# A change to a kernel

A Trainium2 kernel in raw Bass. Each change is traced through the code before it is run; then its result is given, and at the end why.

## The inputs

From the reference program:

~~~python
D_MODEL = 1024
BATCH = 1
SEQ = 512
DEPTH = 2
DEC_BATCH = 8
DEC_SEQ = 1
PAST_LEN = 4096
PAGE_SIZE = 128
N_EVEN = (DEPTH + 1) // 2
N_ODD = DEPTH // 2
CHUNK = 64
CONV_W = 4
EPS = 1e-6
DN_HEADS = 4
DN_DK = 128
DN_DV = 128
DN_QK = DN_HEADS * DN_DK
DN_V = DN_HEADS * DN_DV
DN_CONV_DIM = 2 * DN_QK + DN_V
SSM_HEADS = 8
SSM_P = 64
SSM_INNER = SSM_HEADS * SSM_P
SSM_GROUPS = 2
SSM_N = 128
SSM_CONV_DIM = SSM_INNER + 2 * SSM_GROUPS * SSM_N
MIX_EVEN = DN_V + SSM_INNER
IN_EVEN = DN_CONV_DIM + 2 * DN_HEADS + DN_V + SSM_INNER + SSM_CONV_DIM + SSM_HEADS
GLA_HEADS = 4
GLA_DK = 128
GLA_DV = 256
GLA_K = GLA_HEADS * GLA_DK
GLA_V = GLA_HEADS * GLA_DV
GLA_LR = 16
GLA_NORMALIZER = 16.0
IN_ODD = 2 * GLA_K + 2 * GLA_V + GLA_LR
PEER_HEADS = 8
PEER_DQ = 256
PEER_NKEYS = 128
PEER_TOPK = 16
PEER_N = PEER_NKEYS * PEER_NKEYS
PEER_BLOCK = 256
kernel_name = "hybrid_gdn_ssd_gla_peer_step"
~~~

The reference program's inputs, by name, type and shape:

~~~text
x_prompt: float32 [1, 512, 1024]
x_sample: float32 [8, 1, 1024]
state_dn_conv: float32 [1, 8, 3, 1536]
state_dn: float32 [1, 8, 4, 128, 128]
state_ssm_conv: float32 [1, 8, 3, 1024]
state_ssm: float32 [1, 8, 8, 64, 128]
state_gla: float32 [1, 8, 4, 128, 256]
ln_mix: float32 [2, 1024]
ln_ffn: float32 [2, 1024]
ln_final: float32 [1024]
w_in_even: float32 [1, 1024, 3600]
w_out_even: float32 [1, 1024, 1024]
dn_conv_w: float32 [1, 4, 1536]
dn_a_log: float32 [1, 4]
dn_dt_bias: float32 [1, 4]
dn_norm_w: float32 [1, 128]
ssm_conv_w: float32 [1, 4, 1024]
ssm_conv_b: float32 [1, 1024]
ssm_a_log: float32 [1, 8]
ssm_dt_bias: float32 [1, 8]
ssm_d: float32 [1, 8]
ssm_norm_w: float32 [1, 512]
w_in_odd: float32 [1, 1024, 3088]
gla_w_gate2: float32 [1, 16, 512]
gla_b_gate: float32 [1, 512]
gla_norm_w: float32 [1, 256]
w_out_odd: float32 [1, 1024, 1024]
peer_w_q: float32 [2, 1024, 2048]
peer_keys1: float32 [2, 8, 128, 128]
peer_keys2: float32 [2, 8, 128, 128]
peer_u: float32 [2, 16384, 1024]
peer_v: float32 [2, 16384, 1024]
~~~

## The kernel

This version passes the check below. Parts that the changes do not touch are left out, as marked.

~~~python
import concourse.bass as bass
from concourse import mybir
from contextlib import ExitStack
P = 128
D = 1024
KD = D // P
NP_TOK = 512
NS_TOK = 8
T = 520
EPS = 1e-6
NKEY = 128
TOPK = 16
PH = 8
NEXP = NKEY * NKEY
NPICK = PH * TOPK
RING = 7
SMALL = 8
DIAGS = 4
WSLOTS = 3
STEPS = 138
LEVELS = 7
GC = 32
BIG = 1e30
IDENT, ONES, CAUSAL, STRICT, LEVEL0 = 0, 1, 2, 3, 4
GLAMASK = LEVEL0 + LEVELS
NMASK = GLAMASK + 1
NLOADS = 11
GEMMS = [("even_in", 28), ("even_out", 8), ("query0", 16), ("odd_in", 24), ("odd_out", 8), ("query1", 16)]
BLOCKS = dict(GEMMS)
BASE = {name: sum(b for _, b in GEMMS[:k]) for k, (name, _) in enumerate(GEMMS)}
NBLOCKS = sum(BLOCKS.values())
S = 4
PAIR_AT = (0, 256)
PAIR_N = (256, 264)
MAXN = 264
TILE_AT = (0, 128, 256, 384, 512)
ROWS = (P, P, P, P, NS_TOK)
ORDER = [(name, p) for names in (("even_in", "even_out", "query0"), ("odd_in", "odd_out", "query1"))
         for p in range(2) for name in names]
FIRST_BLOCK = {k: sum(BLOCKS[n] for n, _ in ORDER[:i]) for i, k in enumerate(ORDER)}
UNITS = [(L, t) for L in range(2) for t in (0, 1, S, 2, 3)]
COUNT = [NS_TOK if t == S else NPICK for _, t in UNITS]
FIRST = [sum(COUNT[:u]) for u in range(len(UNITS) + 1)]
HSLOT = (0, 1, 0, 1, 2)
BEFORE = {u: [v for v in range(u) if HSLOT[UNITS[v][1]] == HSLOT[UNITS[u][1]]][-1:] for u in range(len(UNITS))}
END = 1 << 30
EVEN_B, ODD_A, ODD_B = 0, 260, 521
RATE = 6
TOPK_AT = [(-1, 1, -1), (0, 5, 127), (209, 6, 255), (237, 6, 263), (264, 5, 391),
           (423, 3, 519), (521, 5, 647), (723, 6, 775), (751, 6, 783), (785, 3, 911)]
def even_slot(p, off):
    return min(EVEN_B + off, FIRST[2] - 1) if p else -1
def odd_slot(p, off):
    return min(ODD_B + off, FIRST[7] - 1) if p else min(ODD_A + off, FIRST[5] - 1)
def topk_slot(u, off):
    at, _, limit = TOPK_AT[u]
    return -1 if u == 0 else min(at + off, limit)
def step_off(u, i):
    return 5 + i // TOPK_AT[u][1]
def done_off(j):
    return (KD * j + KD - 1) // RATE
E_NORM, E_IN, E_GATE, E_L2, E_SCAN, E_SCAN_LEN = 0, 8, 46, 52, 56, 37
E_SAMPLE, E_MIX, E_OUT, E_QUERY = 130, 162, 169, 186
O_NORM, O_IN, O_GK, O_SCAN, O_SCAN_LEN = 0, 13, 46, 54, 18
O_SAMPLE = 90
O_MIX, O_OUT, O_QUERY = (91, 130), (99, 138), (116, 155)
class Strand:
    def __init__(self, work):
        self.work = work
        self.slot = next(work, END)
    def upto(self, now):
        while self.slot <= now:
            self.slot = next(self.work, END)
def build_program(nc, io):
    f32, u32 = mybir.dt.float32, mybir.dt.uint32
    ALU = mybir.AluOpType
    ACT = mybir.ActivationFunctionType
    X = mybir.AxisListType.X
    with ExitStack() as ctx:
        def sb(name, shape, dt=f32):
            return ctx.enter_context(nc.sbuf_tensor(name, shape, dt))
        sems = {}
        def sem(name):
            if name not in sems:
                sems[name] = ctx.enter_context(nc.semaphore(name))
            return sems[name]
# ... lines 87 to 90 left out
        iota = sb("iota", [P, TOPK])
        oneh = sb("oneh", [P, NS_TOK * NS_TOK])
        eps = sb("eps", [P, 4])
        conv_w = sb("conv_w", [P, 20, 4])
# ... lines 95 to 101 left out
        ps = ctx.enter_context(nc.psum_tensor("ps", [P, 8, 512], f32))
        ident = masks[:, IDENT, :]
        ones = masks[:, ONES, :]
        causal = masks[:, CAUSAL, :]
        def mask4(k):
            return masks[:, k:k + 1, :].to_broadcast([P, 4, P])
        def bank4(bank):
            return ps[:, bank, :].rearrange("p (h i) -> p h i", h=4)
        ring = sb("ring", [P, RING, 2 * D])
        htok = sb("htok", [P, 3, D])
        otok = sb("otok", [P, D])
        diag = sb("diag", [P, DIAGS, P])
        picked = sb("picked", [P, 2, NPICK], u32)
        gates = sb("gates", [P, 2, NPICK])
        ids = sb("ids", [P, 2, NPICK])
        tail_gate = sb("tail_gate", [P, NS_TOK])
        tail_pick = sb("tail_pick", [P, NS_TOK], u32)
        pre = sb("pre", [P, SMALL])
        act_v = sb("act_v", [P, SMALL])
        gated = sb("gated", [P, SMALL])
        hT = sb("hT", [P, KD, MAXN])
        state = sb("state", [P, 1024])
# ... lines 124 to 126 left out
        KEEP = 8912
        keep = sb("keep", [P, KEEP])
        SCRATCH = 11400
        scratch = sb("scratch", [P, SCRATCH])
        class Region:
            def __init__(self, of, size, at=0):
                self.of, self.at, self.end = of, at, size
            def take(self, *shape, dt=f32):
# ... lines 135 to 140 left out
                if dt != f32:
                    v = v.bitcast(dt)
                if len(shape) == 2:
                    v = v.rearrange("p (a b) -> p a b", a=shape[0])
                if len(shape) == 3:
# ... lines 146 to 227 left out
        FINAL = ((0, 256, 7, 792), (256, 128, 9, 916), (384, 136, 10, END - 1))
        def norm_no(k, p):
            return 8 + p if k == 4 else 4 * (k // 2) + 2 * p + k % 2
        def norm_cols(k, p):
            return FINAL[p][0:2] if k == 4 else (PAIR_AT[p], PAIR_N[p])
        def norm_slot(k, p):
            if k == 4:
                return lambda off: FINAL[p][3] + off if p < 2 else END - 1
            if k < 2:
                base = E_NORM if k == 0 else E_OUT
                return lambda off: even_slot(p, base + off)
            base = O_NORM if k == 2 else O_OUT[p]
            return lambda off: odd_slot(p, base + off)
        def square_off(k, c):
            return c if k % 2 == 0 else done_off(c) + 1
        def even_scan(n):
            return lambda off: even_slot(n // 2, E_SCAN + E_SCAN_LEN * (n % 2) + off)
        def odd_scan(n):
            return lambda off: odd_slot(n // 2, O_SCAN + O_SCAN_LEN * (n % 2) + off)
        block = ctx.enter_context(nc.Block())
        @block.sync
        def _(sp):
            n = 0
            for dst, src in ((masks[:, :, :], io["masks"]), (xT[:, :, :], io["xT"]), (ln[:, :, :], io["ln"]),
# ... lines 252 to 255 left out
                             (a_log[:, :], io["a_log"].to_broadcast([P, 12]))):
                sp.dma_start(dst, src).then_inc(sem("params"), 16)
                n += 1
            assert n == NLOADS
# ... lines 260 to 267 left out
        def _(pool):
            LAG = RING
            def even(p):
                def at(off):
                    return even_slot(p, off + LAG)
# ... lines 273 to 280 left out
                for n in (2 * p, 2 * p + 1):
                    slot = even_scan(n)
                    for l in range(1, LEVELS):
                        yield -1 if not p else slot(8 + 2 * (l - 1) + LAG)
                        pool.wait_ge(sem("n_ready"), n + 1)
                        if 6 * n + l > 4:
# ... lines 287 to 309 left out
                def at(off):
                    return odd_slot(p, off + LAG)
# ... lines 312 to 330 left out
                yield at(O_QUERY[p])
                pool.wait_ge(sem("h_ready"), norm_no(3, p) + 1)
                pool.dma_start(keys, io["keys"][1]).then_inc(sem("keys_loaded"), 16)
            def mixers():
                for layer in (even, odd):
                    for p in range(2):
                        yield from layer(p)
                for p in range(3):
                    yield norm_slot(4, p)(20 + LAG)
                    pool.wait_ge(sem("h_ready"), norm_no(4, p) + 1)
                    c0, n = norm_cols(4, p)
                    pool.dma_start(io["o_y"][:, :, c0:c0 + n], y_out[p]).then_inc(sem("y_stored"), 16)
            pool.iota(iota[:, :], pattern=[[1, TOPK]], base=0, channel_multiplier=0,
                      allow_small_or_imprecise_dtypes=True).then_inc(sem("iota_ready"), 1)
            front = Strand(mixers())
            front.upto(-1)
            for u, (L, t) in enumerate(UNITS):
                if t == S:
                    pool.wait_ge(sem("tail_chosen"), L + 1)
                else:
                    pool.wait_ge(sem("chosen"), u + 1)
                for k in range(COUNT[u]):
                    g = FIRST[u] + k
                    index = tail_pick[:, k:k + 1] if t == S else picked[:, HSLOT[t], k:k + 1]
                    if g >= RING:
                        pool.wait_ge(sem("v_done"), g - RING + 1)
                    pool.indirect_dma_start(
                        out=ring[:, g % RING, :], out_offset=None, in_=io["uv"][L],
                        in_offset=bass.IndirectOffsetOnAxis(ap=index, axis=0)).then_inc(sem(f"uv_loaded{g % RING}"), 16)
                    front.upto(g)
            front.upto(END - 1)
            pool.wait_ge(sem("conv_stored"), 32)
            pool.wait_ge(sem("even_stored"), 64)
            pool.wait_ge(sem("gla_stored"), 16)
            pool.wait_ge(sem("gla_chunk_stored0"), 32)
            pool.wait_ge(sem("gla_chunk_stored1"), 32)
            pool.wait_ge(sem("y_stored"), 48)
        @block.tensor
        def _(pe):
            def mm(out, lhsT, rhs, start=True, stop=True):
                return pe.matmul(out, lhsT, rhs, start=start, stop=stop)
            def norm(k, p):
                n = norm_cols(k, p)[1]
                yield norm_slot(k, p)(square_off(k, KD - 1) + 1)
                pe.wait_ge(sem("squares_added"), (norm_no(k, p) + 1) * KD)
                mm(ps[:, 2, 0:n], ones, nacc[:, 0:n]).then_inc(sem("ssq_ready"), 1)
            def gemm(name, p, slot, off, norm):
                n = PAIR_N[p]
                yield slot(p, off)
                pe.wait_ge(sem("h_ready") if norm is not None else sem("mix_ready"),
                           norm_no(norm, p) + 1 if norm is not None else 2 * (name == "odd_out") + p + 1)
                for j in range(BLOCKS[name]):
                    b = FIRST_BLOCK[name, p] + j
# ... lines 384 to 392 left out
            def scan_even(n):
                slot = even_scan(n)
                at = 128 * (n % 2)
                def col(b):
                    return conv[:, b, at:at + P]
# ... lines 398 to 408 left out
                for h in range(4):
                    last = mm(ps[:, 6, h * P:(h + 1) * P], beta[:, n, h:h + 1].to_broadcast([P, P]), ident)
                last.then_inc(sem("rows_ready"), 1)
                yield slot(6)
# ... lines 413 to 422 left out
                for h in range(4):
                    last = pe.transpose(ps[:, 3, h * P:(h + 1) * P], col(4 + h), ident)
                last.then_inc(sem("kk_ready"), 1)
                yield slot(9)
                pe.wait_ge(sem("p0_ready"), n + 1)
                for h in range(4):
                    last = pe.transpose(ps[:, 7, h * P:(h + 1) * P], pmat[:, h, :], ident)
                last.then_inc(sem("x0_ready"), 1)
                yield slot(10)
                for h in range(4):
                    last = pe.transpose(ps[:, 4, h * P:(h + 1) * P], col(8 + h), ident)
                last.then_inc(sem("kk_ready"), 1)
                for l in range(1, LEVELS):
# ... lines 436 to 448 left out
                    if l == 2:
                        for j in range(2):
                            mm(ps[:, 5, j * P:(j + 1) * P], col(16 + j), col(18 + j))
                        for j in range(2):
                            pe.transpose(ps[:, 5, 256 + j * P:256 + (j + 1) * P], col(16 + j), ident)
                    if l == 3:
                        for b in range(4):
                            last = pe.transpose(ps[:, 6, b * P:(b + 1) * P], col(12 + b), ident)
                        last.then_inc(sem("ssm_mm"), 1)
                    if l < LEVELS - 1:
# ... lines 459 to 495 left out
            ROW_BANK = (2, 3, 6, 7)
            def sample_even():
                def slot(off):
                    return even_slot(1, E_SAMPLE + off)
# ... lines 500 to 632 left out
                def slot(off):
                    return odd_slot(1, O_SAMPLE + off)
# ... lines 635 to 659 left out
            def odd(p):
# ... lines 661 to 689 left out
                last.then_inc(sem("sums_ready"), 1)
                yield from gemm("odd_out", p, odd_slot, O_OUT[p], None)
                yield from norm(3, p)
                yield from gemm("query1", p, odd_slot, O_QUERY[p], 3)
            def mixers():
                pe.wait_ge(sem("params"), 16 * NLOADS)
                for layer in (even, odd):
                    for p in range(2):
                        yield from layer(p)
                for p in range(3):
                    yield from norm(4, p)
            def choice():
                for u, (L, t) in enumerate(UNITS):
                    rows, p = ROWS[t], t >= 2
                    at = TILE_AT[t] - PAIR_AT[p]
# ... lines 705 to 710 left out
                    if t == 3:
                        pe.wait_ge(sem("dotted"), FIRST[u - 1])
                    for k in range(2 * PH):
                        if k % 4 == 0:
# ... lines 715 to 719 left out
                    for c in range(KD):
                        last = pe.transpose(ps[0:rows, 4 + c // 4, (c % 4) * P:(c % 4 + 1) * P], hT[:, c, at:at + rows], ident)
                    last.then_inc(sem("htok_mm"), 1)
                    if t == S:
# ... lines 724 to 726 left out
                        for side in range(2):
                            last = pe.transpose(ps[:, 7, side * NS_TOK:(side + 1) * NS_TOK], ids[0:NS_TOK, side, :],
                                                ident[0:NS_TOK, 0:NS_TOK])
                        last.then_inc(sem("tail_mm"), 1)
            def spread(L, b):
                if b >= 2:
                    pe.wait_ge(sem("dotted"), FIRST[5 * L + 2] + b - 1)
                for h in range(2):
                    last = mm(ps[:, 4 + 2 * (b % 2) + h, :], ident[0:NS_TOK, b:b + 1].to_broadcast([NS_TOK, P]),
                              htok[0:NS_TOK, 2, 512 * h:512 * h + 512])
                last.then_inc(sem("spread"), 1)
            front, choose = Strand(mixers()), Strand(choice())
            front.upto(-1)
            choose.upto(-1)
            for u, (L, t) in enumerate(UNITS):
                if t == S:
                    pe.wait_ge(sem("tail_chosen"), L + 1)
                    pe.wait_ge(sem("htok_ready"), u + 2)
                    spread(L, 0)
                    spread(L, 1)
                if u:
                    pe.wait_ge(sem("added"), u)
                for k in range(COUNT[u]):
                    g = FIRST[u] + k
                    pe.wait_ge(sem("weighed"), g + 1)
                    for h in range(2):
                        if t == S:
                            out, weight = ps[0:NS_TOK, h, :], diag[:, g % DIAGS, 0:NS_TOK]
                        else:
                            out, weight = ps[:, h, :], diag[:, g % DIAGS, :]
                        last = mm(out, weight, ring[:, g % RING, D + 512 * h:D + 512 * h + 512], k == 0, k == COUNT[u] - 1)
                    last.then_inc(sem("v_done"), 1)
                    if t == S and k + 2 < NS_TOK:
                        spread(L, k + 2)
                    front.upto(g)
                    choose.upto(g)
                pe.wait_ge(sem("otok_ready"), u + 1)
                rows = ROWS[t]
                for c in range(KD):
                    out = ps[:, 0, c * rows:(c + 1) * rows] if t == S else ps[:, c // 4, (c % 4) * P:(c % 4 + 1) * P]
                    last = pe.transpose(out, otok[0:rows, c * P:(c + 1) * P], ident[0:rows, 0:rows])
                last.then_inc(sem("out_mm"), 1)
            front.upto(END - 1)
        @block.scalar
        def _(act):
            def f(out, in_, func, **k):
                return act.activation(out, in_, func, **k)
            def square(k, p, c):
                c0, n = norm_cols(k, p)
                q = norm_no(k, p)
                if k == 4:
                    act.wait_ge(sem("added"), FINAL[p][2])
                elif k % 2:
                    act.wait_ge(sem("gemm_free"), FIRST_BLOCK[("even_out", "odd_out")[k // 2], p] + c + 1)
                elif k:
                    act.wait_ge(sem("added"), (2, 5)[p])
                if q * KD + c > 1:
                    act.wait_ge(sem("squares_added"), q * KD + c - 1)
                f(nsq[:, c % 2, 0:n], xT[:, c, c0:c0 + n], ACT.Square).then_inc(sem("squares_ready"), 1)
            def root(k, p):
                n = norm_cols(k, p)[1]
                act.wait_ge(sem("ssq_ready"), norm_no(k, p) + 1)
                f(nrt[:, 0:n], ps[:, 2, 0:n], ACT.Sqrt, scale=1.0 / D, bias=eps[:, 0:1]).then_inc(sem("root_ready"), 1)
            def norm(k, p):
                slot = norm_slot(k, p)
                for c in range(KD):
                    yield slot(square_off(k, c))
                    square(k, p, c)
                yield slot(square_off(k, KD - 1) + 2)
                root(k, p)
            def copy(name, p, j, dst):
                b = FIRST_BLOCK[name, p] + j
                act.wait_ge(sem("gemm_done"), b + 1)
                f(dst, ps[:, 2 + b % 2, 0:PAIR_N[p]], ACT.Copy).then_inc(sem("gemm_free"), 1)
            def query_copies(L, p, slot, off):
                for j in range(2 * PH):
                    yield slot(p, off + done_off(j) + 1)
                    if p and j == 0:
                        for name, count in ((("even_stored", 64),), (("gla_chunk_stored0", 32), ("gla_chunk_stored1", 32)))[L]:
                            act.wait_ge(sem(name), count)
                    copy(f"query{L}", p, j, query[:, j, 0:PAIR_N[p]])
            def roots(count, out, in_, scale, e):
                act.wait_ge(sem("sums_ready"), count)
                f(out, in_, ACT.Sqrt, scale=scale, bias=eps[:, e:e + 1]).then_inc(sem("roots_ready"), 1)
            def scan_even(n):
                slot = even_scan(n)
# ... lines 813 to 817 left out
                for l in range(1, LEVELS):
                    yield slot(12 + 3 * (l - 1))
                    act.wait_ge(sem("vt_mm"), 6 * n + l)
                    f(vt, bank4(2), ACT.Copy).then_inc(sem("vt_ready"), 1)
                yield slot(29)
                act.wait_ge(sem("wt_mm"), n + 1)
                f(wt, bank4(7), ACT.Copy, scale=-1.0).then_inc(sem("wt_ready"), 1)
                yield slot(30)
                act.wait_ge(sem("vn_mm"), n + 1)
                f(vn, bank4(2), ACT.Copy).then_inc(sem("vn_ready"), 1)
            def even(p):
                n = PAIR_N[p]
                yield from norm(0, p)
                for j in range(28):
# ... lines 832 to 836 left out
                    else:
                        copy("even_in", p, j, gz[:, j - 20, 0:n])
                    if j % 4 == 1 and 4 < j < 24:
                        i = j // 4 - 1
                        act.wait_ge(sem("conv_done"), 20 * p + 4 * i + 4)
# ... lines 842 to 862 left out
                act.wait_ge(sem("gates_abs"), p + 1)
                f(g_abs[:, r], g_abs[:, r], ACT.Exp, scale=-1.0).then_inc(sem("gates_exp"), 1)
                if p == 0:
                    f(neg_a, a_log[:, :], ACT.Exp)
# ... lines 867 to 888 left out
            def scan_odd(n):
                slot = odd_scan(n)
                yield slot(1)
                act.wait_ge(sem("dm_ready"), n + 1)
                f(e_q, dm, ACT.Exp)
                f(e_k, dm, ACT.Exp, scale=-1.0)
                f(e_b, bt, ACT.Exp)
                f(dl, dl, ACT.Exp).then_inc(sem("exps_ready"), 1)
                yield slot(3)
                act.wait_ge(sem("v_mm"), n + 1)
                f(vtok, ps[:, 3:5, :].rearrange("p b (v i) -> p (b v) i", v=4), ACT.Copy).then_inc(sem("vtok_ready"), 1)
            def odd(p):
                n = PAIR_N[p]
# ... lines 902 to 907 left out
                act.wait_ge(sem("glr_ones"), p + 1)
                f(glrT[0:16, 0:n], ps[0:16, 4, 0:n], ACT.Copy).then_inc(sem("glr_ready"), 1)
                yield odd_slot(p, O_GK + 4)
                act.wait_ge(sem("gk_abs"), p + 1)
                f(gk2, gk2, ACT.Exp, scale=-1.0).then_inc(sem("act_gk"), 1)
                if p:
                    f(sm_a2, sm_a2, ACT.Exp, scale=-1.0).then_inc(sem("act_gk"), 1)
                act.wait_ge(sem("act_gk"), (1, 4)[p])
                f(gk2, gk2, ACT.Ln, bias=eps[:, 2:3]).then_inc(sem("act_gk"), 1)
                if p:
                    f(sm_a2, sm_a2, ACT.Ln, bias=eps[:, 2:3]).then_inc(sem("act_gk"), 1)
                    yield odd_slot(p, O_GK + 5)
                    act.wait_ge(sem("sm_gk"), 1)
                    f(sm_a, sm_a, ACT.Exp, scale=1.0 / 16).then_inc(sem("sm_alpha"), 1)
                for i in range(2):
                    yield from scan_odd(2 * p + i)
# ... lines 924 to 937 left out
            def mixers():
                act.wait_ge(sem("params"), 16 * NLOADS)
                act.wait_ge(sem("eps_ready"), 1)
                for layer in (even, odd):
                    for p in range(2):
                        yield from layer(p)
                for p in range(3):
                    yield from norm(4, p)
            def choice():
                for u, (L, t) in enumerate(UNITS):
                    rows = ROWS[t]
                    yield topk_slot(u, 4)
                    act.wait_ge(sem("score_mm"), u + 1)
                    if u:
                        act.wait_ge(sem("chosen"), u)
                    f(score[0:rows].rearrange("p (b k) i -> p b (k i)", b=4), ps[0:rows, 4:8, :], ACT.Copy)\
                        .then_inc(sem("score_ready"), 1)
                    yield topk_slot(u, 6)
                    act.wait_ge(sem("htok_mm"), u + 1)
                    for v in BEFORE[u]:
                        act.wait_ge(sem("dotted"), FIRST[v + 1])
                    f(htok[0:rows, HSLOT[t], :].rearrange("p (b i) -> p b i", b=2), ps[0:rows, 4:6, :], ACT.Copy)\
                        .then_inc(sem("htok_ready"), 1)
                    yield topk_slot(u, step_off(u, 122))
                    act.wait_ge(sem("best_diff"), u + 1)
                    f(diff[0:rows], diff[0:rows], ACT.Exp).then_inc(sem("best_exp"), 1)
            front, choose = Strand(mixers()), Strand(choice())
            front.upto(-1)
            choose.upto(-1)
            for u, (L, t) in enumerate(UNITS):
                for k in range(COUNT[u]):
                    g = FIRST[u] + k
                    s = g % SMALL
                    act.wait_ge(sem("dotted"), g + 1)
                    f(act_v[:, s:s + 1], pre[:, s:s + 1], ACT.Gelu_apprx_tanh).then_inc(sem("gelu_done"), 1)
                    act.wait_ge(sem("gelu_done"), g + 1)
                    gate = tail_gate[:, k:k + 1] if t == S else gates[:, HSLOT[t], k:k + 1]
                    f(gated[:, s:s + 1], act_v[:, s:s + 1], ACT.Copy, scale=gate).then_inc(sem("gated"), 1)
                    act.wait_ge(sem("gated"), g + 1)
                    if g >= DIAGS:
                        act.wait_ge(sem("v_done"), g - DIAGS + 1)
                    if t == S:
                        dst, src = diag[:, g % DIAGS, 0:NS_TOK], oneh[:, k * NS_TOK:(k + 1) * NS_TOK]
                    else:
                        dst, src = diag[:, g % DIAGS, :], ident
                    f(dst, src, ACT.Copy, scale=gated[:, s:s + 1]).then_inc(sem("weighed"), 1)
                    front.upto(g)
                    choose.upto(g)
                act.wait_ge(sem("v_done"), FIRST[u + 1])
                if u:
                    act.wait_ge(sem("out_mm"), u)
                rows = ROWS[t]
                f(otok[0:rows].rearrange("p (b i) -> p b i", b=2), ps[0:rows, 0:2, :], ACT.Copy).then_inc(sem("otok_ready"), 1)
            front.upto(END - 1)
        @block.vector
        def _(dve):
            tt, stt, tsc, cp = dve.tensor_tensor, dve.scalar_tensor_tensor, dve.tensor_scalar, dve.tensor_copy
            SUB, ADD, MUL = ALU.subtract, ALU.add, ALU.mult
            scale = float(P) ** -0.5
            def signal(name):
                dve.drain()
                dve.sem_inc(sem(name), 1)
            def bc(v, n):
                return v.rearrange("p (k a) -> p k a", a=1).to_broadcast([P, v.shape[1], n])
            def at_end(v):
                return v[:, :, P - 1:P]
            def add_square(k, p, c):
                n = norm_cols(k, p)[1]
                dve.drain()
                dve.wait_ge(sem("squares_ready"), norm_no(k, p) * KD + c + 1)
                if c == 0:
                    cp(nacc[:, 0:n], nsq[:, 0, 0:n]).then_inc(sem("squares_added"), 1)
                else:
                    tt(nacc[:, 0:n], nacc[:, 0:n], nsq[:, c % 2, 0:n], ADD).then_inc(sem("squares_added"), 1)
            def scale_rows(k, p):
                c0, n = norm_cols(k, p)
# ... lines 1014 to 1016 left out
                dve.wait_ge(sem("root_ready"), norm_no(k, p) + 1)
                if k == 0 and p or k == 2:
                    dve.wait_ge(sem("htok_mm"), (2, None, 5, 7)[k + p - (k == 0)] if k else 2)
                dve.reciprocal(nrt[:, 0:n], nrt[:, 0:n])
                dve.drain()
                out = y_out[p] if k == 4 else hT
                for c in range(KD):
                    if c == 4:
                        yield slot(off + 1)
                    last = stt(out[:, c, 0:n], xT[:, c, c0:c0 + n], ln[:, k, c:c + 1], nrt[:, 0:n], MUL, MUL)
                last.then_inc(sem("h_ready"), 1)
            def norm(k, p):
                slot = norm_slot(k, p)
                for c in range(KD):
                    yield slot(square_off(k, c) + 1)
                    add_square(k, p, c)
                yield from scale_rows(k, p)
            def residual(name, p, k):
                c0, n = PAIR_AT[p], PAIR_N[p]
                slot = norm_slot(k, p)
                for j in range(KD):
# ... lines 1038 to 1040 left out
                    x = xT[:, j, c0:c0 + n]
                    tt(x, ps[:, 2 + b % 2, 0:n], x, ADD).then_inc(sem("gemm_free"), 1)
                    if j:
                        add_square(k, p, j - 1)
# ... lines 1045 to 1047 left out
            def conv_block(p, j):
# ... lines 1049 to 1056 left out
                else:
                    cp(hist[:, j, :], x[:, 256:259])
                tsc(y, x[:, 3:259], conv_w[:, j, 3:4], conv_b[:, j:j + 1], MUL, ADD)
                for s in range(1, 4):
                    dve.drain()
                    last = stt(y, x[:, 3 - s:259 - s], conv_w[:, j, 3 - s:4 - s], y, MUL, ADD)
                last.then_inc(sem("conv_done"), 1)
            def conv_sample():
                def wcol(k):
                    return conv_w[:, :, k:k + 1].to_broadcast([P, 20, NS_TOK])
# ... lines 1067 to 1069 left out
                for k in range(3):
                    tt(tmp_c, buf_c[:, k], wcol(k), MUL)
                    dve.drain()
                    tt(acc_c, acc_c, tmp_c, ADD)
                    cp(new_c[:, k], x_new if k == 2 else buf_c[:, k + 1])
                    dve.drain()
                tt(conv[:, :, 256:264], acc_c, conv_b[:, :].rearrange("p (n a) -> p n a", a=1).to_broadcast([P, 20, NS_TOK]), ADD)
                signal("conv_done")
            def l2_scale(p, r):
                n = PAIR_N[p]
                for b in range(0, 4, 2):
                    yield even_slot(p, E_L2 + 2 + 2 * r + b // 2)
                    if b == 0:
                        dve.wait_ge(sem("roots_ready"), 4 * p + r + 1)
                    v = sq8[:, 4 * r + b:4 * r + b + 2, 0:n]
                    dve.reciprocal(v, v)
                    dve.drain()
                    x = conv[:, 4 * r + b:4 * r + b + 2, 0:n]
                    tt(x, x, v, MUL)
                signal("l2_done")
# ... lines 1090 to 1103 left out
            def gates_even_end(p):
                count = 2 + p
                r = slice(2 * p, 2 * p + count)
                dve.wait_ge(sem("gates_act"), p + 1)
                tt(g_sp[:, r], g_sp[:, r], g_abs[:, r], ADD)
                if p == 0:
                    tsc(neg_a, neg_a, -1.0, None, MUL)
                dve.drain()
                tt(g12[:, r], g_sp[:, r, 0:12], neg_a.rearrange("p (a c) -> p a c", a=1).to_broadcast([P, count, 12]), MUL)
                signal("g_ready")
            def scan_even(n):
                slot = even_scan(n)
                at = 128 * (n % 2)
                def cols(a, b):
                    return conv[:, a:b, at:at + P]
# ... lines 1119 to 1124 left out
                dve.drain()
                tsc(dec, dec, 0.0, None, ALU.min).then_inc(sem("dec_ready"), 1)
                tt(kb, cols(4, 8), bank4(6), MUL).then_inc(sem("kb_ready"), 1)
                yield slot(6)
# ... lines 1129 to 1194 left out
            ROW_BANK = (2, 3, 6, 7)
            def sample_even():
                def slot(off):
                    return even_slot(1, E_SAMPLE + off)
                S_ = slice(256, 264)
# ... lines 1200 to 1337 left out
            def chunks(v):
                return v.rearrange("p h (c i) -> p (h c) i", i=GC)
# ... lines 1340 to 1376 left out
            def sample_odd():
                def slot(off):
                    return odd_slot(1, O_SAMPLE + off)
                yield slot(0)
                tsc(sm_q, oproj[:, 0:4, 256:264], scale, None, MUL).then_inc(sem("sm_q_ready"), 1)
                dve.wait_ge(sem("sm_alpha"), 1)
                for q in range(4):
# ... lines 1384 to 1403 left out
            def mix_odd(p):
                n = PAIR_N[p]
                signal("mixed")
                for b in range(0, 4, 2):
# ... lines 1408 to 1411 left out
                    for k in range(2 * b, 2 * b + 4):
                        stt(hT[:, k, 0:n], hT[:, k, 0:n], head_w[:, 9 + k % 2:10 + k % 2], o_r[:, k // 2, 0:n], MUL, MUL)
                yield odd_slot(p, O_MIX[p] + 5)
                dve.wait_ge(sem("gz_ready"), 3 + p)
# ... lines 1416 to 1418 left out
            def odd(p):
                yield from norm(2, p)
                dve.memset(glrT[0:17, :], 1.0)
                signal("glr_ones")
                yield from gates_odd(p)
                for i in range(2):
                    yield from scan_odd(2 * p + i)
                if p:
                    yield from sample_odd()
                yield from mix_odd(p)
                yield from residual("odd_out", p, 3)
            def mixers():
                for c, v in enumerate((EPS, P * EPS, 1.0)):
                    dve.memset(eps[:, c:c + 1], v)
                dve.memset(g_raw, 0.0)
                dve.memset(oneh[:, :], 0.0)
                dve.drain()
                dve.memset(oneh[:, 0:NS_TOK * NS_TOK:NS_TOK + 1], 1.0)
                signal("eps_ready")
                dve.wait_ge(sem("params"), 16 * NLOADS)
# ... lines 1439 to 1443 left out
            def topk_step(u, i):
                L, t = UNITS[u]
                rows = ROWS[t]
                R = slice(0, rows)
                if i == 0:
                    dve.wait_ge(sem("score_ready"), u + 1)
                if i < 80:
                    part, k = divmod(i, 16)
                    src, vals, idx = score[R, k, :], topv[R, k, :], topi[R, k, :]
                elif 82 <= i < 122:
                    part, k = divmod(i - 82, 8)
                    src, vals, idx = cand[R, k, :], bests[R, k, :], bestj[R, k, :]
                else:
                    part, k = None, 0
                if k == 0:
                    dve.drain()
                if part == 0:
                    dve.max(vals[:, 0:8], src)
                elif part == 1:
                    dve.max_index(idx[:, 0:8], vals[:, 0:8], src)
                elif part == 2:
                    dve.match_replace(out=src, in_to_replace=vals[:, 0:8], in_values=src, imm_value=-3e38)
                elif part == 3:
                    dve.max(vals[:, 8:16], src)
                elif part == 4:
                    dve.max_index(idx[:, 8:16], vals[:, 8:16], src)
                elif i == 80:
                    cp(topf[R], topi[R])
                elif i == 81:
                    v = topv[R].rearrange("p (h s) a -> p h s a", s=2)
                    tt(cand[R].rearrange("p h (a b) -> p h a b", a=TOPK),
                       v[:, :, 0, :].rearrange("p h (a b) -> p h a b", b=1).to_broadcast([rows, PH, TOPK, TOPK]),
                       v[:, :, 1:2, :].to_broadcast([rows, PH, TOPK, TOPK]), ADD)
                elif i == 122:
                    tt(diff[R], bests[R], bests[R, :, 0:1].to_broadcast([rows, PH, TOPK]), SUB)\
                        .then_inc(sem("best_diff"), 1)
                elif i < 133:
                    side, j = divmod(i - 123, 5)
                    op, by = ((ALU.logical_shift_right, 4), (ALU.bitwise_and, 15))[side]
                    e4 = eq[R].rearrange("p h (k a) -> p h k a", a=TOPK)
                    if j == 0:
                        tsc(posu[R], bestj[R], by, None, op)
                    elif j == 1:
                        cp(posf[R], posu[R])
                    elif j == 2:
                        tt(eq[R].rearrange("p h (k a) -> p (h k) a", a=TOPK),
                           posf[R].rearrange("p h (k a) -> p (h k) a", a=1).to_broadcast([rows, NPICK, TOPK]),
                           iota[R].rearrange("p (k a) -> p k a", k=1).to_broadcast([rows, NPICK, TOPK]), ALU.is_equal)
                    elif j == 3:
                        of = topf[R].rearrange("p (h s) a -> p h s a", s=2)[:, :, side:side + 1, :]
                        tt(e4, e4, of.to_broadcast([rows, PH, TOPK, TOPK]), MUL)
                    else:
                        dve.reduce_sum(ids[R, side, :], eq[R].rearrange("p h (k a) -> p (h k) a", a=TOPK), axis=X)
                elif i == 133:
                    dst = ids[R, 0, :] if t == S else picked[R, HSLOT[t], :]
                    stt(dst, ids[R, 0, :], float(NKEY), ids[R, 1, :], MUL, ADD)
                elif i == 134:
                    dve.wait_ge(sem("best_exp"), u + 1)
                    dve.reduce_sum(ssum[R], diff[R], axis=X)
                elif i == 135:
                    dve.reciprocal(ssum[R], ssum[R])
                elif i == 136:
                    for v in BEFORE[u]:
                        if t != S:
                            dve.wait_ge(sem("weighed"), FIRST[v + 1])
                    dst = ids[R, 1, :] if t == S else gates[R, HSLOT[t], :]
                    tt(dst.rearrange("p (h k) -> p h k", h=PH), diff[R],
                       ssum[R].rearrange("p (h a) -> p h a", a=1).to_broadcast([rows, PH, TOPK]), MUL)
                elif i == 137:
                    dve.sem_inc(sem("chosen"), 1)
            def choice():
                for u, (L, t) in enumerate(UNITS):
                    if u == 0:
                        dve.wait_ge(sem("iota_ready"), 1)
                    for i in range(STEPS):
                        yield topk_slot(u, step_off(u, i))
                        topk_step(u, i)
                    if t == S:
                        yield topk_slot(u, step_off(u, STEPS - 1) + 1)
                        dve.wait_ge(sem("tail_mm"), L + 1)
                        for v in BEFORE[u]:
                            dve.wait_ge(sem("weighed"), FIRST[v + 1])
                        cp(tail_pick[:, :], ps[:, 7, 0:NS_TOK])
                        cp(tail_gate[:, :], ps[:, 7, NS_TOK:2 * NS_TOK])
                        signal("tail_chosen")
            def add_out(u):
                dve.wait_ge(sem("out_mm"), u + 1)
                t = UNITS[u][1]
                x = xT[:, :, TILE_AT[t]:TILE_AT[t] + ROWS[t]]
                if t == S:
                    y = ps[:, 0, 0:KD * NS_TOK].rearrange("p (c b) -> p c b", c=KD)
                else:
                    y = ps[:, 0:2, :].rearrange("p b (c i) -> p (b c) i", c=4)
                tt(x, x, y, ADD).then_inc(sem("added"), 1)
            front, choose = Strand(mixers()), Strand(choice())
            front.upto(-1)
            choose.upto(-1)
            for u, (L, t) in enumerate(UNITS):
                if t != S:
                    dve.wait_ge(sem("htok_ready"), u + 1)
                for k in range(COUNT[u]):
                    g = FIRST[u] + k
                    if t == S:
                        dve.wait_ge(sem("spread"), L * NS_TOK + k + 1)
                        h = ps[:, 4 + 2 * (k % 2):6 + 2 * (k % 2), :]
                    else:
                        h = htok[:, HSLOT[t], :]
                    dve.wait_ge(sem(f"uv_loaded{g % RING}"), 16 * (g // RING + 1))
                    x = ring[:, g % RING, 0:D]
                    if t == S:
                        x = x.rearrange("p (b i) -> p b i", b=2)
                    stt(x, x, 1.0, h, MUL, MUL, accum_out=pre[:, g % SMALL:g % SMALL + 1]).then_inc(sem("dotted"), 1)
                    if k == 1 and u:
                        add_out(u - 1)
                    front.upto(g)
                    choose.upto(g)
            add_out(len(UNITS) - 1)
            front.upto(END - 1)
INPUTS = dict(
    masks=(P, NMASK, P), xT=(P, KD, T), ln=(P, 5, KD), conv_w=(P, 20, 4), conv_b=(P, 20), small_w=(P, KD, 16),
    glr_w=(P, KD, 16), head_w=(P, 16), gate2=(17, 512), small_b=(1, 16), a_log=(1, 12),
    conv_buf=(P, 3, 20, NS_TOK), s_dn=(P, 32 * P), s_ssm=(P, NS_TOK * 512), s_gla=(P, 32 * 256),
    keys0=(P, 16, NKEY), keys1=(P, 16, NKEY), weights=(NBLOCKS, P, D),
    uv0=(NEXP, 2 * D), uv1=(NEXP, 2 * D))
OUTPUTS = dict(
    o_y=(P, KD, T), o_conv_p=(P, 3, 20), o_conv_s=(P, 3, 20, NS_TOK), o_dn=(P, 9, 512), o_ssm=(P, 9, 512),
    o_gla=(P, 9, 1024))
def constant_masks():
    import numpy as np
    r, c = np.arange(P)[:, None], np.arange(P)[None, :]
    m = [r == c, r == r + 0 * c, c >= r, c > r]
    for l in range(LEVELS):
        s = 1 << l
        m.append((r // (2 * s) == c // (2 * s)) & (r // s < c // s))
    m.append((r // GC == c // GC) & (c >= r))
    return np.ascontiguousarray(np.stack(m, axis=1).astype(np.float32))
def kernel(**inp):
# ... lines 1581 to 1583 left out
    A = {k: np.asarray(v) for k, v in inp.items()}
    f = np.ascontiguousarray
    def rows(w):
        return w.reshape(KD, P, -1).transpose(1, 0, 2)
    def blocks(w):
        return w.reshape(KD, P, -1, P).transpose(2, 1, 0, 3).reshape(-1, P, D)
    def cols(v):
        return v.reshape(-1, P).T
# ... lines 1592 to 1599 left out
    ins = dict(
# ... lines 1601 to 1611 left out
        gate2=np.concatenate([A["gla_w_gate2"][0], A["gla_b_gate"]], axis=0),
        small_b=np.concatenate([A["dn_dt_bias"][0], A["ssm_dt_bias"][0], zero(4, np.float32)])[None],
        a_log=np.concatenate([A["dn_a_log"][0], A["ssm_a_log"][0]])[None],
        conv_buf=conv_buf.reshape(NS_TOK, 3, 20, P).transpose(3, 1, 2, 0),
        s_dn=A["state_dn"][0].transpose(2, 0, 1, 3).reshape(P, -1),
# ... lines 1617 to 1628 left out
    io = {k: nc.dram_tensor("in_" + k, s, f32, kind="ExternalInput").ap() for k, s in INPUTS.items()}
    for k, s in INPUTS.items():
        assert ins[k].shape == s and ins[k].dtype == np.float32, (k, ins[k].shape, s)
    io.update({k: nc.dram_tensor("out_" + k, s, f32, kind="ExternalOutput").ap() for k, s in OUTPUTS.items()})
    for k in ("keys", "uv"):
# ... lines 1634 to 1638 left out
    new = r["out_o_conv_s"].transpose(3, 1, 2, 0).reshape(1, NS_TOK, 3, 2560)
    dn = r["out_o_dn"].reshape(P, 9, 4, P).transpose(1, 2, 0, 3)[None]
    ssm = r["out_o_ssm"].reshape(P, 9, 8, 64).transpose(1, 2, 3, 0)[None]
    gla = r["out_o_gla"].reshape(P, 9, 4, 256).transpose(1, 2, 0, 3)[None]
    return (f(y[None, :NP_TOK]), f(y[NP_TOK:, None]), f(tail[..., :1536]), f(dn[:, :1]), f(tail[..., 1536:]),
            f(ssm[:, :1]), f(gla[:, :1]), f(new[..., :1536]), f(dn[:, 1:]), f(new[..., 1536:]), f(ssm[:, 1:]),
            f(gla[:, 1:]))
~~~

## The check

Each version is built for the chip and then run in the instruction-level simulator with its race detector on. The run must end, and the outputs must be finite and agree with the reference within bounds. A version can fail by a data race, a semaphore race, a deadlock, NaN or inf, wrong values, a read of memory that it has not written, or a refusal by the build. The simulator fills memory that was never written with NaN and refuses most reads of bytes that still belong to an earlier tile.

## Change 1, to the kernel above

~~~diff
--- before.py
+++ after.py
@@ -41,6 +41,10 @@
 UNITS = [(L, t) for L in range(2) for t in (0, 1, S, 2, 3)]
 COUNT = [NS_TOK if t == S else NPICK for _, t in UNITS]
 FIRST = [sum(COUNT[:u]) for u in range(len(UNITS) + 1)]
+ASIDE = [t != S and u < 8 and k % 4 == 2 for u, (_, t) in enumerate(UNITS) for k in range(COUNT[u])]
+SUMMED = [sum(ASIDE[:g]) for g in range(len(ASIDE) + 1)]
+TURNED = [g - n for g, n in enumerate(SUMMED)]
+HAS_ASIDE = [any(ASIDE[FIRST[u]:FIRST[u + 1]]) for u in range(len(UNITS))]
 HSLOT = (0, 1, 0, 1, 2)
 BEFORE = {u: [v for v in range(u) if HSLOT[UNITS[v][1]] == HSLOT[UNITS[u][1]]][-1:] for u in range(len(UNITS))}
 END = 1 << 30
@@ -352,8 +356,10 @@
                 for k in range(COUNT[u]):
                     g = FIRST[u] + k
                     index = tail_pick[:, k:k + 1] if t == S else picked[:, HSLOT[t], k:k + 1]
-                    if g >= RING:
-                        pool.wait_ge(sem("v_done"), g - RING + 1)
+                    if g >= RING and ASIDE[g - RING]:
+                        pool.wait_ge(sem("side_done"), SUMMED[g - RING + 1])
+                    elif g >= RING:
+                        pool.wait_ge(sem("v_done"), TURNED[g - RING + 1])
                     pool.indirect_dma_start(
                         out=ring[:, g % RING, :], out_offset=None, in_=io["uv"][L],
                         in_offset=bass.IndirectOffsetOnAxis(ap=index, axis=0)).then_inc(sem(f"uv_loaded{g % RING}"), 16)
@@ -748,14 +754,16 @@
                     pe.wait_ge(sem("added"), u)
                 for k in range(COUNT[u]):
                     g = FIRST[u] + k
-                    pe.wait_ge(sem("weighed"), g + 1)
-                    for h in range(2):
-                        if t == S:
-                            out, weight = ps[0:NS_TOK, h, :], diag[:, g % DIAGS, 0:NS_TOK]
-                        else:
-                            out, weight = ps[:, h, :], diag[:, g % DIAGS, :]
-                        last = mm(out, weight, ring[:, g % RING, D + 512 * h:D + 512 * h + 512], k == 0, k == COUNT[u] - 1)
-                    last.then_inc(sem("v_done"), 1)
+                    if not ASIDE[g]:
+                        pe.wait_ge(sem("weighed"), TURNED[g + 1])
+                        d = TURNED[g] % DIAGS
+                        for h in range(2):
+                            if t == S:
+                                out, weight = ps[0:NS_TOK, h, :], diag[:, d, 0:NS_TOK]
+                            else:
+                                out, weight = ps[:, h, :], diag[:, d, :]
+                            last = mm(out, weight, ring[:, g % RING, D + 512 * h:D + 512 * h + 512], k == 0, k == COUNT[u] - 1)
+                        last.then_inc(sem("v_done"), 1)
                     if t == S and k + 2 < NS_TOK:
                         spread(L, k + 2)
                     front.upto(g)
@@ -973,17 +981,21 @@
                     act.wait_ge(sem("gelu_done"), g + 1)
                     gate = tail_gate[:, k:k + 1] if t == S else gates[:, HSLOT[t], k:k + 1]
                     f(gated[:, s:s + 1], act_v[:, s:s + 1], ACT.Copy, scale=gate).then_inc(sem("gated"), 1)
-                    act.wait_ge(sem("gated"), g + 1)
-                    if g >= DIAGS:
-                        act.wait_ge(sem("v_done"), g - DIAGS + 1)
-                    if t == S:
-                        dst, src = diag[:, g % DIAGS, 0:NS_TOK], oneh[:, k * NS_TOK:(k + 1) * NS_TOK]
-                    else:
-                        dst, src = diag[:, g % DIAGS, :], ident
-                    f(dst, src, ACT.Copy, scale=gated[:, s:s + 1]).then_inc(sem("weighed"), 1)
+                    if not ASIDE[g]:
+                        act.wait_ge(sem("gated"), g + 1)
+                        d = TURNED[g]
+                        if d >= DIAGS:
+                            act.wait_ge(sem("v_done"), d - DIAGS + 1)
+                        if t == S:
+                            dst, src = diag[:, d % DIAGS, 0:NS_TOK], oneh[:, k * NS_TOK:(k + 1) * NS_TOK]
+                        else:
+                            dst, src = diag[:, d % DIAGS, :], ident
+                        f(dst, src, ACT.Copy, scale=gated[:, s:s + 1]).then_inc(sem("weighed"), 1)
                     front.upto(g)
                     choose.upto(g)
-                act.wait_ge(sem("v_done"), FIRST[u + 1])
+                if HAS_ASIDE[u]:
+                    continue
+                act.wait_ge(sem("v_done"), TURNED[FIRST[u + 1]])
                 if u:
                     act.wait_ge(sem("out_mm"), u)
                 rows = ROWS[t]
@@ -1505,7 +1517,7 @@
                 elif i == 136:
                     for v in BEFORE[u]:
                         if t != S:
-                            dve.wait_ge(sem("weighed"), FIRST[v + 1])
+                            dve.wait_ge(sem("gated"), FIRST[v + 1])
                     dst = ids[R, 1, :] if t == S else gates[R, HSLOT[t], :]
                     tt(dst.rearrange("p (h k) -> p h k", h=PH), diff[R],
                        ssum[R].rearrange("p (h a) -> p h a", a=1).to_broadcast([rows, PH, TOPK]), MUL)
@@ -1522,10 +1534,26 @@
                         yield topk_slot(u, step_off(u, STEPS - 1) + 1)
                         dve.wait_ge(sem("tail_mm"), L + 1)
                         for v in BEFORE[u]:
-                            dve.wait_ge(sem("weighed"), FIRST[v + 1])
+                            dve.wait_ge(sem("gated"), FIRST[v + 1])
                         cp(tail_pick[:, :], ps[:, 7, 0:NS_TOK])
                         cp(tail_gate[:, :], ps[:, 7, NS_TOK:2 * NS_TOK])
                         signal("tail_chosen")
+            def add_v(g):
+                u = [v for v in range(len(UNITS)) if FIRST[v] <= g][-1]
+                weight = gated[:, g % SMALL:g % SMALL + 1]
+                dve.wait_ge(sem("gated"), g + 1)
+                if SUMMED[g] == SUMMED[FIRST[u]]:
+                    if u:
+                        dve.wait_ge(sem("out_mm"), u)
+                    last = tsc(otok[:, :], ring[:, g % RING, D:2 * D], weight, None, MUL)
+                else:
+                    last = stt(otok[:, :], ring[:, g % RING, D:2 * D], weight, otok[:, :], MUL, ADD)
+                last.then_inc(sem("side_done"), 1)
+            def join_out(u):
+                dve.wait_ge(sem("v_done"), TURNED[FIRST[u + 1]])
+                dve.wait_ge(sem("side_done"), SUMMED[FIRST[u + 1]])
+                x = otok.rearrange("p (b i) -> p b i", b=2)
+                tt(x, x, ps[:, 0:2, :], ADD).then_inc(sem("otok_ready"), 1)
             def add_out(u):
                 dve.wait_ge(sem("out_mm"), u + 1)
                 t = UNITS[u][1]
@@ -1553,7 +1581,11 @@
                     if t == S:
                         x = x.rearrange("p (b i) -> p b i", b=2)
                     stt(x, x, 1.0, h, MUL, MUL, accum_out=pre[:, g % SMALL:g % SMALL + 1]).then_inc(sem("dotted"), 1)
-                    if k == 1 and u:
+                    if g >= 2 and ASIDE[g - 2]:
+                        add_v(g - 2)
+                    if k == 1 and u and HAS_ASIDE[u - 1]:
+                        join_out(u - 1)
+                    if k == 3 and u:
                         add_out(u - 1)
                     front.upto(g)
                     choose.upto(g)
~~~

### Trace

1. The diff, in order.
- Constants: `ASIDE`, `SUMMED`, `TURNED`, `HAS_ASIDE`. Picks with k % 4 == 2 of non-S units with u < 8 are set aside.
- Pool: the ring reuse wait becomes `side_done` or a renumbered `v_done`.
- PE: skips aside picks; the `diag` slot becomes `TURNED[g] % DIAGS`.
- ACT: no diag for aside picks; units with aside picks skip the `otok` copy through `continue`.
- DVE step 136 and the tail copies: `weighed` becomes `gated`.
- DVE: new `add_v` (ring, `gated`, `otok`, `side_done`) and `join_out` (`otok`, PSUM banks 0 and 1, `otok_ready`).
- DVE loop: `add_v(g - 2)`, `join_out(u - 1)` at k == 1, and `add_out(u - 1)` moved from k == 1 to k == 3.

2. Constants. `FIRST` is 0, 128, 256, 264, 392, 520, 648, 776, 784, 912, 1040. Units 2 and 7 are S. Units 0, 1, 3, 4, 5, 6 have aside picks, at k = 2, 6, ..., 126, 32 each. `SUMMED[128]` = 32, `TURNED[128]` = 96, `TURNED[256]` = 192. k = 0 and k = 127 are never aside, so `k == 0` and `k == COUNT[u] - 1` still issue the start and stop matmuls.

3. Pool. For g = 9, pick 2 is aside: the wait is `side_done` >= `SUMMED[3]` = 1, the first add. For g = 10, pick 3 needs `v_done` >= `TURNED[4]` = 3, which is picks 0, 1, 3. At g = 261, pick 254 needs `side_done` >= 64, the last of unit 1. Could the load wait for an add that itself needs the load? `add_v(254)` sits at g = 256, and the load of 261 comes five picks later, so the order is forward. Each semaphore has one incrementing engine. This closes.

4. Diag slots. ACT writes `d % DIAGS` with d = `TURNED[g]` and waits `v_done` >= d - 3. PE reads `TURNED[g] % DIAGS` after `weighed` >= `TURNED[g + 1]`, which is d + 1 for a kept pick. For g = 3, d = 2, slot 2 and weighed 3 on both sides. The counts match.

5. `add_v`. At g = 4 it handles pick 2: `gated` >= 3, then `SUMMED[2] == SUMMED[0]` selects `tsc` into all of `otok`, so its first bytes are written before any `stt` reads them. Pick 6 at g = 8 reads `otok` back. Is the same-engine read after write ordered? The Trainium skill's VectorE page warns that a read right after a write without a semaphore can be stale. Here `add_v(6)` waits `gated` >= 7, and ACT reached that only after `dotted` >= 7, incremented by an instruction after `add_v(2)` on the strict FIFO Vector queue. That chain lies between the two, so nothing unordered is evident. Operands are SBUF with a [P, 1] fp32 scalar, legal for VectorE.

6. `gated` slot reuse: ACT overwrites slot g % 8 at pick g + 8 after `dotted` >= g + 9, which DVE issues after `add_v(g)` at step g + 2. The `gates` overwrite in step 136 now waits for `gated`, the last reader of `gates`. Both close.

7. `join_out(0)` runs at g = 129: `v_done` >= 96 and `side_done` >= 32. The last add, pick 126, is issued at g = 128, earlier in the queue. PE holds banks 0 and 1 until `added`, so the PSUM read is not met by a write. `otok_ready` rises to 1 and PE transposes, giving `out_mm` 1. The sum closes.

8. `add_out` at k == 3. PE runs `if u: pe.wait_ge(sem("added"), u)` before the first pick of unit u. Does DVE need anything from PE's unit u before its own k = 3? In a 128-pick unit the main line at k = 2 and 3 needs only `uv_loaded`; at g = 131 the load waits for pick 124, finished in unit 0. DVE mixer work at slots 128 to 130 also now precedes the add, while PE's mixer work of those slots follows its wait. Those bodies (`scan_even`, `sample_even`) are partly left out, so that part is not decided.

9. The same question in the S unit, u = 2. PE does `spread(L, 0)` and `spread(L, 1)`, so `spread` = 2, then waits `added` >= 2. Further spreads come only from `if t == S and k + 2 < NS_TOK: spread(L, k + 2)`, inside the pick loop behind that wait.
DVE in unit 2:
- k = 0, g = 256: `spread` >= 1, met; `add_v(254)`.
- k = 1, g = 257: `spread` >= 2, met; `join_out(1)` raises `otok_ready` to 2. PE transposes for unit 1 then raise `out_mm` to 2.
- k = 2, g = 258: `dve.wait_ge(sem("spread"), L * NS_TOK + k + 1)` asks for 3.
- k = 3: `add_out(1)`, the increment taking `added` from 1 to 2, stands behind it.

10. PE's position needs a check, since `join_out(1)` comes after PE's unit 1 loop. PE waits `otok_ready` >= 2 at the end of unit 1, gets it only from DVE at g = 257, and only then enters unit 2 and issues the two spreads. But DVE at g = 256 already needs `spread` >= 1, before `join_out(1)`. So step 9 is corrected: the cycle closes two picks sooner. DVE at k = 0 waits for `spread` 1, PE waits for `otok_ready` 2, and DVE alone can supply that, since ACT does `if HAS_ASIDE[u]: continue`. Before the change ACT supplied it at the end of unit 1, independent of DVE's unit 2.

11. Could another supplier break it? `otok_ready` has only ACT's skipped copy and `join_out`; `spread` has only the helper called in unit S. No other path exists. Even without this cycle, the one of step 9 would hold.

12. Weighing. The numbering, the ring release and the `otok` sum close by counts. The stall at the entry of unit 2 is certain on every schedule: DVE at g = 256 on `spread`, PE on `otok_ready`. A stall sooner, at unit 1, is possible through mixer slots and would be of the same kind. A data race reported first on the DVE read-back of `otok` is the remaining alternative, weakened by the `dotted` to `gated` chain. The forecast is a deadlock.

Verdict before the run: it deadlocks (chance of passing: 2 in 100).

### Result

The version deadlocked.

~~~text
DeadlockException: Deadlock detected!
simulate(): machine quiescent with 14 timeline(s) still parked — deadlock:
  Core 0: DVE waits for PE, PE waits for DVE.
  Core 0: DVE is stuck at I-20597 (TensorCopy, kernel.py:1201): ssm_out_mm (Sem167) is 3 and must be >= 4. PE I-6727 (Matmult, kernel.py:377) would add 1, but comes 8 instructions after I-6719, where PE is stuck.
  Core 0: PE is stuck at I-6719 (EventSemaphore, just before kernel.py:377): added (Sem177) is 0 and must be >= 1. DVE I-20608 (TensorTensor, kernel.py:156
~~~

## Trying a fix

The message, cut at its end, has DVE I-20597 waiting for `ssm_out_mm` 4 at 3; PE's supplier is I-6727, behind I-6719, which waits for `added` 1. With `added` 0, PE is at the entry of unit 1, before slot 128. `if k == 3 and u:` lets DVE run the mixer slots 128 to 130 before `add_out(0)`; `k == 1` let only slot 128 precede it. The copy likely belongs to slot 129 or 130. A repair must put `add_out` back at k == 1. Steps 9 and 10 found the same slip at unit 2, and unit 7 has it too: DVE's first `spread` wait precedes `join_out`, which PE needs to reach `spread`. There the last `add_v` and `join_out` must end the previous unit, after slot 255 or 775, with the side sum kept.

~~~diff
--- before.py
+++ after.py
@@ -1582,12 +1582,15 @@
                         x = x.rearrange("p (b i) -> p b i", b=2)
                     stt(x, x, 1.0, h, MUL, MUL, accum_out=pre[:, g % SMALL:g % SMALL + 1]).then_inc(sem("dotted"), 1)
-                    if g >= 2 and ASIDE[g - 2]:
+                    if t != S and g >= 2 and ASIDE[g - 2]:
                         add_v(g - 2)
-                    if k == 1 and u and HAS_ASIDE[u - 1]:
+                    if t != S and k == 1 and u and HAS_ASIDE[u - 1]:
                         join_out(u - 1)
-                    if k == 3 and u:
+                    if k == 1 and u:
                         add_out(u - 1)
                     front.upto(g)
                     choose.upto(g)
+                if HAS_ASIDE[u] and UNITS[u + 1][1] == S:
+                    add_v(FIRST[u + 1] - 2)
+                    join_out(u)
             add_out(len(UNITS) - 1)
             front.upto(END - 1)
~~~

DVE again runs only slot 128 before `add_out(0)`, as in the passing kernel. Before unit 2 it handles pick 254 and joins, so `otok_ready` reaches 2 before `spread` is asked for; `add_out(1)` then needs only `spread` 2. Each aside pick is still added once. The remaining risks are the `otok` read-back without a drain, ordered through `dotted` and `gated`, and any left-out wait on the renumbered `v_done` or `weighed`. These weigh less than the closed cycles. Chance of passing: 84 in 100.

The patched version passed the check.

The run confirms that the reported stall is gone and no other shows; the patched version was not run on a chip. The patch cures the cycles and keeps the side sum. Where the next unit is not an S unit, it gives up the two picks between `join_out` and `add_out`: at k == 1 DVE waits for PE's transposes at once. "A repair must put `add_out` back at k == 1" is too strong: `join_out` and `add_out` at k == 0 would also precede slot 129. The line of the stuck copy is left out, but its place in slot 129 or 130 follows: in slot 128 or earlier it would have stood ahead of the add in the kernel that passed too. No run tested the unit 2 and 7 lines alone.

## Why change 1 failed

Work ahead of an increment on one engine must not need work behind the wait for that increment on another. The rule comes from the queues' program order and the message. In the original kernel `if k == 1 and u:` put the add before `front.upto(129)`, and ACT's copy raised `otok_ready` without DVE's next unit. A chip would be harmed: these are real semaphore waits in program order, and the Trainium skill's page on debugging hangs lists unsatisfiable waits as a cause.

The trace in hindsight. The forecast was right, but it ranked a later cycle first. Step 10's cycle at g = 256 is real by the code, yet it was never met: the run stopped in unit 1.

Step 8 came near the reported pair and left it undecided because `scan_even` is partly left out; the result settles that doubt.

False steps:
- Step 8, "slots 128 to 130 also now precedes the add": slot 128 already did, so only 129 and 130 are new.
- Step 12, "certain on every schedule": the stall at unit 2 is not reached.
- Step 7, "PE holds banks 0 and 1 until `added`": PE's transposes write those banks before `added`, once `otok_ready` is met; since `join_out` raises `otok_ready` itself, the conclusion stands.

Step 10's fault is absent from the patched version: the unit before S ends with `add_v(FIRST[u + 1] - 2)` and `join_out(u)`. Step 9's is removed by the add at k == 1.

To carry over. When an increment is moved later in one engine's queue, or into another engine's queue, list every wait that now stands ahead of it, interleaved mixer work included, and check that no matching increment lies, directly or through further engines, behind a wait for the moved one.
